# A change to a kernel

A Trainium2 kernel in raw Bass. Each change is traced through the code before it is run; then its result is given, and at the end why.

## The inputs

From the reference program:

~~~python
D_MODEL = 1024
BATCH = 1
SEQ = 512
DEPTH = 2
N_MEM = 256
EPS = 1e-6
MLA_HEADS = 8
MLA_Q_RANK = 384
MLA_KV_RANK = 256
MLA_NOPE = 64
MLA_ROPE = 32
MLA_V = 64
ROPE_BASE = 10000.0
Q_BLOCK = 128
HG_HEADS = 4
HG_KEY = 128
HG_VAL = 128
HG_CHUNK = 64
HG_KW = HG_HEADS * HG_KEY
HG_VW = HG_HEADS * HG_VAL
GM_GROUPS = 4
GM_GROUP_CH = 128
GM_CHUNK = 128
GM_WIDTH = GM_GROUPS * GM_GROUP_CH
X_HEADS = 4
X_HEAD_DIM = D_MODEL // X_HEADS
D_FF = -(-8 * D_MODEL // (3 * 256)) * 256
IN_SIZES = (MLA_Q_RANK, MLA_KV_RANK, MLA_ROPE,
            HG_KW, HG_KW, HG_VW, HG_VW,
            2 * GM_WIDTH,
            3 * D_MODEL)
IN_WIDTH = sum(IN_SIZES)
kernel_name = "hybrid_mla_hgrn2_gmlp_block"
_drawn_inputs = setup_inputs
def setup_inputs(seed: int = 0) -> dict:
    key = jax.random.key(seed)
    ks = iter(jax.random.split(key, 40))
    f32 = jnp.float32
    def w(shape, fan_in):
        return jax.random.normal(next(ks), shape, f32) * fan_in ** -0.5
    def gain(shape):
        return 1.0 + 0.05 * jax.random.normal(next(ks), shape, f32)
    L = DEPTH
    x = jax.random.normal(next(ks), (BATCH, SEQ, D_MODEL), f32)
    mem = jax.random.normal(next(ks), (BATCH, N_MEM, D_MODEL), f32)
    offset = jax.random.randint(next(ks), (BATCH, 1), 0, 1024, dtype=jnp.int32)
    positions = offset + jnp.arange(SEQ, dtype=jnp.int32)[None, :]
    return {
        "x": x, "mem": mem, "positions": positions,
        "mix_norm": gain((L, D_MODEL)),
        "w_in": w((L, D_MODEL, IN_WIDTH), D_MODEL),
        "mla_q_norm": gain((L, MLA_Q_RANK)),
        "mla_w_uq": w((L, MLA_Q_RANK, MLA_HEADS * (MLA_NOPE + MLA_ROPE)), MLA_Q_RANK),
        "mla_kv_norm": gain((L, MLA_KV_RANK)),
        "mla_w_ukv": w((L, MLA_KV_RANK, MLA_HEADS * (MLA_NOPE + MLA_V)), MLA_KV_RANK),
        "hg_lower_bounds": 0.5 * jax.random.normal(next(ks), (L, HG_KW), f32),
        "hg_head_norm": gain((L, HG_VAL)),
        "gm_ln_g": gain((L, GM_WIDTH)),
        "gm_ln_b": 0.02 * jax.random.normal(next(ks), (L, GM_WIDTH), f32),
        "gm_w_s": w((L, GM_GROUPS, GM_CHUNK, GM_CHUNK), GM_CHUNK),
        "gm_b_s": 1.0 + 0.02 * jax.random.normal(next(ks), (L, GM_GROUPS, GM_CHUNK), f32),
        "w_branch_a": w((L, MLA_HEADS * MLA_V, D_MODEL), MLA_HEADS * MLA_V),
        "w_branch_b": w((L, HG_VW, D_MODEL), HG_VW),
        "w_branch_c": w((L, GM_WIDTH, D_MODEL), GM_WIDTH),
        "w_mix_out": w((L, D_MODEL, D_MODEL), D_MODEL),
        "xa_norm": gain((L, D_MODEL)),
        "mem_norm": gain((L, D_MODEL)),
        "xa_w_q": w((L, D_MODEL, D_MODEL), D_MODEL),
        "xa_w_kv": w((L, D_MODEL, 2 * D_MODEL), D_MODEL),
        "xa_w_o": w((L, D_MODEL, D_MODEL), D_MODEL),
        "ffn_norm": gain((L, D_MODEL)),
        "ffn_w_in": w((L, D_MODEL, 2 * D_FF), D_MODEL),
        "ffn_w_out": w((L, D_FF, D_MODEL), D_FF),
        "final_norm": gain((D_MODEL,)),
    }
def setup_inputs(seed=0):
    import zlib
    import numpy as np
    out = dict(_drawn_inputs(seed))
    spreads = {}
    factors = {'mla_q_norm': 8.0,
     'mla_kv_norm': 6.441,
     'hg_lower_bounds': 12.187,
     'gm_ln_g': 3.35,
     'gm_ln_b': 8.0,
     'gm_b_s': 6.175,
     'xa_norm': 8.0,
     'mem_norm': 5.479}
    for name, (base, spread) in spreads.items():
        noise = np.random.default_rng([zlib.crc32(name.encode()), seed]).standard_normal(out[name].shape)
        drawn = base * np.exp(spread * noise) if base else spread * noise
        out[name] = __import__('jax').numpy.asarray(drawn.astype(out[name].dtype))
    for name, factor in factors.items():
        out[name] = (out[name] * factor).astype(out[name].dtype)
    return out
~~~

## The kernel

This version passes the check below. Parts that the changes do not touch are left out, as marked.

~~~python
from contextlib import ExitStack
import numpy as np
import concourse.bass as bass
from concourse import mybir
F32 = mybir.dt.float32
F32R = mybir.dt.float32r
BF16 = mybir.dt.bfloat16
I32 = mybir.dt.int32
ALU = mybir.AluOpType
ACT = mybir.ActivationFunctionType
AX = mybir.AxisListType
P = 128
DM, T, L, NM = 1024, 512, 2, 256
EPS = 1e-6
KT = DM // P
TT = T // P
QR, KVR, NOPE, ROPE, VD, HA = 384, 256, 64, 32, 64, 8
HG, CH = 4, 64
NCH = T // CH
XH, XD = 4, 256
FF = 2816
FT = FF // P
O_CQ, O_CKV = 0, QR
O_KR = O_CKV + KVR
O_HQ = O_KR + ROPE
O_HF, O_HI, O_HG = O_HQ + 512, O_HQ + 1024, O_HQ + 1536
O_GU = O_HQ + 2048
O_GV = O_GU + 512
O_GATE = O_GV + 512
NEG = -1e30
VECS = [("mix_norm", 8, L), ("final_norm", 8, 1), ("xa_norm", 8, L), ("mem_norm", 8, L), ("ffn_norm", 8, L), ("mla_q_norm", 3, L),
        ("mla_kv_norm", 2, L), ("hg_head_norm", 1, L), ("gm_ln_g", 4, L), ("gm_ln_b", 4, L),
        ("hg_lower_bounds", 4, L)]
VROW, VCUR, VN = {}, {}, {}
_r = _c = 0
for _n, _k, _l in VECS:
    VROW[_n], VCUR[_n], VN[_n] = _r, _c, _k
    _r += _k * _l
    _c += _k
VROWS, VCOLS = _r, _c
LEVELS = [32, 16, 8, 4, 2, 1]
NL = len(LEVELS)
CUM, SUF = NL, NL + 1
C_ID, C_TRI, C_IDB, C_NEGB, C_SEG = 0, P, 2 * P, 5 * P // 2, 3 * P
C_MASK = C_SEG + (NL + 2) * P
C_FREQ = C_MASK + (NL + 1) * P
CCOLS = C_FREQ + 2
TABLES = 5
# ... lines 49 to 63 left out
    same = s // CH == t // CH
    c[:, C_SEG + CUM * P:C_SEG + (CUM + 1) * P] = same & (s <= t)
    c[:, C_SEG + SUF * P:C_SEG + (SUF + 1) * P] = same & (s > t)
    c[:, C_MASK + NL * P:C_MASK + (NL + 1) * P] = np.eye(P)
    freq = (10000.0 ** (-np.arange(0, ROPE, 2) / ROPE)).astype(np.float32)
    c[NOPE:NOPE + half, C_FREQ] = freq
    c[NOPE + half:NOPE + ROPE, C_FREQ] = freq
    c[NOPE:NOPE + half, C_FREQ + 1] = -1.0
    c[NOPE + half:NOPE + ROPE, C_FREQ + 1] = 1.0
    return c
def plan():
    u = lambda name, j=0: ("u", name, j)
    p = [u("gv", 0), ("norm", "mix"), ("angle", 0), u("gv", 1), ("lb",), u("gv", 2), ("angle", 1), u("gv", 3), u("hf", 0), ("gm_sum",), ("gm_ws",)]
    p += [u("gu", 0), ("gm_mean",), u("gu", 1), ("gm_var",), ("f_1", 0), u("gu", 2), ("f_2", 0), ("angle", 2), u("gu", 3), ("angle", 3)]
    p += [u("hi", 0), ("f_3", 0), ("gm_vt",), ("angle", 4), u("hq", 0), ("sin",), ("gm_mix",), u("hg", 0), ("hg_vt", 0)]
    for h in range(HG):
        n = h + 1
        more = n < HG
        nxt = [u("hq", n), u("hf", n), u("hi", n), u("hg", n)] if more else [u("cq", 0), u("cq", 1), u("cq", 2), u("gate_b", 0)]
        p += [("hg_lf", h), u("gate_c", 2 * h)]
        p += [("hg_exp", h, 0), nxt[0], u("y_c", 2 * h), ("hg_attn", h, 0), u("gate_c", 2 * h + 1), ("hg_state", h, 0)]
        p += ([("hg_norm", h - 1)] if h else []) + [("hg_exp", h, 1), nxt[1], ("hg_out", h, 0)] + ([("hg_ob", h - 1)] if h else [])
        p += [u("y_c", 2 * h + 1)] + ([("f_1", n)] if more else [])
        p += [("hg_attn", h, 1), nxt[2], ("hg_state", h, 1)] + ([("f_2", n)] if more else []) + [nxt[3], ("hg_out", h, 1)]
        p += [("f_3", n), ("hg_vt", n)] if more else []
    p += [("cq_split",), u("ckv", 0), ("hg_norm", HG - 1), ("norm_q",), u("ckv", 1), ("hg_ob", HG - 1), u("kr"), ("kr_swap",), u("q", 0), ("norm_kv",)]
    p += [("kr_rot",), ("q_swap", 0), u("k", 0), ("q_rot", 0), u("v"), u("gate_b", 1)]
    for h in range(HA):
        p += [("mla_s", h), u("y_b", h)]
        if h + 1 < HA:
            p += [u("q", h + 1), ("q_swap", h + 1), u("k", h + 1), ("mla_t", h), ("q_rot", h + 1)]
            p += [u("gate_b", h + 2) if h + 2 < HA else u("gate_a", 0), ("mla_v", h)]
        else:
            p += [u("gate_a", 1), ("mla_t", h), ("mla_v", h)]
    for j in range(8):
        p += ([u("gate_a", j)] if j > 1 else []) + ([("mem_1",)] if j == 4 else [("mem",)] if j == 6 else []) + [u("y_a", j)]
    p += [u("xk", 0), u("xk", 1)] + [u("mix", j) for j in range(8)]
    p += [u("xk", 2), u("xk", 3), ("norm", "xa"), u("xq", 0), u("xq", 1), u("xq", 2), ("x_s", 0), u("xq", 3), u("xk", 4)]
    p += [("x_s", 1), ("x_t", 0), u("xk", 5)] + [u("xv", j) for j in range(4)] + [("x_t", 1), u("xq", 4), ("x_v", 0)]
    p += [u("xq", 5), u("xk", 6), ("x_s", 2), ("x_v", 1), u("xk", 7), u("xq", 6), ("x_t", 2), u("xq", 7), u("xv", 4), ("x_s", 3)]
    p += [u("xv", 5), u("xv", 6), u("xv", 7), ("x_t", 3), ("x_v", 2), ("x_v", 3)]
    p += [u("xo", j) for j in range(8)]
    for j in range(FT):
        p += [u("fg", j)] + ([("norm", "ffn")] if j == 0 else []) + [u("fu", j)]
    p += [u("fo", j) for j in range(24)]
    return p
PLAN = plan()
READERS_PLAN = list(PLAN)
for _s in (("norm", "mix"), ("norm", "ffn")):
    _i = READERS_PLAN.index(_s)
    READERS_PLAN[_i - 1:_i + 1] = [_s, READERS_PLAN[_i - 1]]
UNITS = [s[1:] for s in PLAN if s[0] == "u"]
UNIT_AT = {s: n for n, s in enumerate(UNITS)}
NU = len(UNITS)
FO_KT = [8, 8, 6]
GATES = [u for u in UNITS if u[0][:5] == "gate_"]
GATE_AT = {u: i for i, u in enumerate(GATES)}
Y_OF = [("y_" + u[0][-1], u[1]) for u in GATES]
NS, NR = 4, 3
LEFT_OUT = UNIT_AT[("k", 4)]
PLACE = [n + (n >= LEFT_OUT) for n in range(NU)]
assert (NU + 1) % NS == 0 and (NU + 1) % NR == 0
def user(place):
    return place - (place >= LEFT_OUT)
def freed(n):
    places = [PLACE[n] + NS] + ([PLACE[n] + 1 + NS] if PLACE[n] + 1 == LEFT_OUT else [])
    return [user(q) for q in places if q != LEFT_OUT and user(q) < NU]
P_OFF = [0, 128, 384, 768]
PT_OFF = [0, 512, 896, 1152]
def shape_of(name, j):
    if name == "cq" or name == "ckv":
        return KT, P
    if name == "kr":
        return KT, NOPE + ROPE
    if name in ("y_a", "y_b", "y_c"):
        return 4, P
    if name == "q":
        return QR // P, NOPE + ROPE
    if name == "k":
        return KVR // P, NOPE
    if name == "v":
        return KVR // P, HA * VD
    if name == "xv":
        return 2, 512
    if name == "fo":
        return FO_KT[j % 3], P
    return KT, P
def build(nc, a, out, known):
    counted = {"mark": {}, "base": {}, "total": {}, "bank": {}, "last": {}}
# ... lines 153 to 155 left out
    with ExitStack() as ctx:
        sems = {}
        def sem(name):
            if name not in sems:
                sems[name] = ctx.enter_context(nc.semaphore(name))
            return sems[name]
        for e in ("tensor", "vector", "scalar", "gpsimd"):
            sem(e + "_done")
        def did(engine, *step):
            count[engine] = count.get(engine, 0) + 1
            counted["mark"][step] = (engine, phase[0], count[engine])
            return sem(engine + "_done"), 1
        def after(l, *step):
            engine, of, n = mark.get(step, ("tensor", "before", 1))
            s = sem(engine + "_done")
            if of == "before":
                return s, n
            b, t = base.get(engine, 1), total.get(engine, 1)
            if of == "after":
                return s, b + L * t + n
            if phase[0] == "after":
                return s, b + (L - 1) * t + n
            return s, l * t + (b + n)
        def own(l, engine):
            n = count.get(engine, 0)
            s = sem(engine + "_done")
            if phase[0] == "before":
                return s, n
            b, t = base.get(engine, 1), total.get(engine, 1)
            return (s, l * t + (b + n)) if phase[0] == "layer" else (s, b + L * t + n)
        def before(l, *step):
            engine, _, n = mark.get(step, ("tensor", "before", 1))
            b, t = base.get(engine, 1), total.get(engine, 1)
            return sem(engine + "_done"), l * t + max(b + n - t, 1)
        def earlier(l, engine):
            b, t = base.get(engine, 1), total.get(engine, 1)
            return sem(engine + "_done"), l * t + b
        def starts(engine):
            phase[0] = "before"
            count[engine] = 0
        def layers(engine):
            counted["base"][engine] = count[engine]
            phase[0] = "layer"
            count[engine] = 0
        def ends(engine):
            counted["total"][engine] = count[engine]
            phase[0] = "after"
            count[engine] = 0
        TILE = 2048
        start = (nc.sbuf_base + 31) // 32 * 32
        def at(name, tile, shape, dt=F32):
            return nc.alloc_sbuf_tensor_at(name, shape, dt, offset=start + int(tile * TILE))
        xT = at("xT", 0, [P, KT, T])
        hH = at("hH", 8, [P, KT, T], F32R)
        hL = at("hL", 16, [P, KT, T], F32R)
        raw = at("raw", 24, [P, NR, 1024])
        wH = at("wH", 30, [P, NS, 1024], F32R)
        wL = at("wL", 38, [P, NS, 1024], F32R)
# ... lines 214 to 217 left out
        ident = at("ident", 51.75, [P, P])
# ... lines 219 to 222 left out
        vecs = at("vecs", 53, [P, P])
# ... lines 224 to 232 left out
        RA, RB, RC = B0 + 8, B0 + 16, B0 + 24
        gate = at("gate", RC, [P, 2, T])
        ytmp = at("ytmp", RC + 2, [P, T])
        sqs = at("sqs", RC + 3, [P, T])
        sq = at("sq", RC + 4, [P, 2, T])
# ... lines 238 to 241 left out
        W = RC + 8
        rh = at("rh", W + 24.75, [P, T])
        gv = at("gv", B0, [P, 4, T])
# ... lines 245 to 300 left out
        xq = at("xq", W + 6, [P, 2, T])
# ... lines 302 to 313 left out
        rows = at("rows", W, [P, P])
# ... lines 315 to 317 left out
        PS = ctx.enter_context(nc.psum_tensor("PS", [P, 8, 512], F32))
        def bank(*step):
            return PS[:, bank_of.get(step, 0), :]
        def col(name, j=0):
            return cur[:, VCUR[name] + j:VCUR[name] + j + 1]
        block = ctx.enter_context(nc.Block())
        def source(l, name, j):
            def cols(w, lo, n, k0=0, kt=None):
                rows_ = w.shape[1] if kt is None else kt * P
                return w[bass.ds(l, 1), k0:k0 + rows_, lo:lo + n].rearrange("o (k p) n -> p (o k) n", p=P)
# ... lines 328 to 355 left out
        def quarter(n):
            c = slice(n * DM // 4, (n + 1) * DM // 4)
            return xin[:, :, c], a["x"][0].rearrange("(i p) d -> p i d", p=P)[:, :, c]
        per_slot = [sum(1 for q in PLACE if q % NR == s) for s in range(NR)]
        @block.sync
        def _(sp):
            starts("sync")
            sp.dma_start(*quarter(0)).then_inc(sem("x_in0"), 16)
            sp.dma_start(rows[0:VROWS, :], a["vectors"]).then_inc(sem("vectors_in"), 16)
            sp.dma_start(*quarter(1)).then_inc(sem("x_in1"), 16)
            layers("sync")
            with sp.Fori(0, L) as l:
                for n, (name, j) in enumerate(UNITS):
                    kt, m = shape_of(name, j)
                    if PLACE[n] >= NR:
                        sp.wait_ge(*after(l, "lo", user(PLACE[n] - NR)))
                    else:
                        sp.wait_ge(*before(l, "lo", user(PLACE[n] - NR + NU + 1)))
                    if (name, j) == ("cq", 0):
                        sp.sem_inc(sem("cq_slot_free"), 1)
                    dst = raw[:, PLACE[n] % NR, 0:kt * m].rearrange("p (k n) -> p k n", k=kt)
                    if name == "v":
                        src = a["mla_w_ukv"][bass.ds(l, 1)].rearrange("o (k p) (h c) -> p (o k) h c", p=P, c=NOPE + VD)
                        dst = dst.rearrange("p k (h c) -> p k h c", c=VD)
                        for k in range(kt):
                            sp.dma_start(dst[:, k], src[:, k, :, NOPE:NOPE + VD]).then_inc(sem(f"raw_in{PLACE[n] % NR}"), 16)
                    else:
                        sp.dma_start(dst, source(l, name, j)).then_inc(sem(f"raw_in{PLACE[n] % NR}"), 16)
            ends("sync")
        n_v = UNIT_AT[("v", 0)]
        def raw_in(l, n):
            s = PLACE[n] % NR
            extra = 1 if PLACE[n_v] % NR == s else 0
            k = sum(1 for q in PLACE[:n + 1] if q % NR == s) + (1 if extra and n >= n_v else 0)
            return sem(f"raw_in{s}"), l * (16 * (per_slot[s] + extra)) + 16 * k
        @block.gpsimd
        def _(pool):
            starts("gpsimd")
            nc.gpsimd.memset(ones[:], 1.0).then_inc(*did("gpsimd", "ones"))
            for kt in range(KT - 1):
                pool.wait_ge(*after(None, "x0", kt))
                if kt >= 3:
                    pool.wait_ge(*after(None, "sqs", "start", kt - 2))
                nc.gpsimd.tensor_tensor(sqs[:] if kt == 0 else sq[:, kt % 2, :], xT[:, kt, :], xT[:, kt, :], ALU.mult)\
                    .then_inc(*did("gpsimd", "sq", "start", kt))
            layers("gpsimd")
            with pool.Fori(0, L) as l:
                for n, (name, j) in enumerate(UNITS):
                    kt, m = shape_of(name, j)
                    w = kt * m
                    pool.wait_ge(*after(l, "hi", n))
                    s, r = PLACE[n] % NS, PLACE[n] % NR
                    nc.gpsimd.tensor_tensor(wL[:, s, 0:w], raw[:, r, 0:w], wH[:, s, 0:w].bitcast(F32), ALU.subtract).then_inc(*did("gpsimd", "lo", n))
            ends("gpsimd")
        @block.tensor
        def _(pe):
            starts("tensor")
            readers, fresh = [None] * 8, [False] * 8
            turn = [0]
            def take(l, step, reader, keep=False):
                b = 7 if keep else turn[0] % 7
                turn[0] += not keep
                if fresh[b]:
                    pe.wait_ge(*before(l, *last_reader.get(b, ("x0", 0))))
                elif readers[b]:
                    pe.wait_ge(*after(l, *readers[b]))
                fresh[b] = False
                readers[b] = reader
                counted["bank"][step] = b
                return PS[:, b, :]
            pe.wait_ge(sem("ident_in"), 16)
            for kt in range(KT):
                b = take(None, ("x_t", kt), ("x0", kt))
                if kt % 2 == 0:
                    pe.wait_ge(sem(f"x_in{kt // 2}"), 16)
                for i in range(TT):
                    last = nc.tensor.transpose(b[:, i * P:(i + 1) * P], xin[:, i, kt * P:(kt + 1) * P], ident[:])
                last.then_inc(*did("tensor", "x_t", kt))
                if kt == 0:
                    b = take(None, ("vecs_t",), ("vecs",))
                    pe.wait_ge(sem("vectors_in"), 16)
                    nc.tensor.transpose(b[:, 0:VROWS], rows[0:VROWS, :], ident[0:VROWS, 0:VROWS]).then_inc(*did("tensor", "vecs_t"))
            pe.wait_ge(*after(None, "x0", KT - 1))
            pe.wait_ge(*after(None, "vecs"))
            layers("tensor")
            def unit(l, name, j):
                n = UNIT_AT[(name, j)]
                s = PLACE[n] % NS
                kts, m = shape_of(name, j)
                pe.wait_ge(*after(l, "lo", n))
                def product(o, xh, xl, first=True, last=True, key=None, k0=0):
                    for k in range(kts):
                        if name == "gv" and j == 0:
                            pe.wait_ge(sem("mix_h_ready"), l * KT + (k + 1))
                        elif key:
                            pe.wait_ge(*after(l, *key(k)))
                        w0, w1 = wH[:, s, k * m:(k + 1) * m], wL[:, s, k * m:(k + 1) * m]
                        nc.tensor.matmul(o, w0, xh(k0 + k), start=(first and k == 0), stop=False)
                        nc.tensor.matmul(o, w0, xl(k0 + k), start=False, stop=False)
                        ins = nc.tensor.matmul(o, w1, xh(k0 + k), start=False, stop=(last and k == kts - 1))
                    return ins
                me = ("u", name, j)
                tile = lambda t: (lambda k: t[:, k, :])
                from_h = ("gv", "gu", "hq", "hf", "hi", "hg", "cq", "ckv", "kr", "gate_a", "gate_b", "gate_c", "xq", "fg", "fu")
                if name in from_h:
                    key = None
                    if name == "xq" and j == 0:
                        key = lambda k: ("h_lo", "xa", k)
                    if name == "fg" and j == 0:
                        key = lambda k: ("h_lo", "ffn", k)
                    o = take(l, me, ("sc", name, j))[0:m, :]
                    ins = product(o, tile(hH), tile(hL), key=key)
                elif name in ("y_a", "y_b", "y_c"):
                    xh, xl = {"a": (oaH, oaL), "b": (obH, obL), "c": (gcH, gcL)}[name[-1]]
                    key = None
                    if j == 0:
                        key = lambda k: ("o_lo", name[-1], k)
                    ins = product(take(l, me, ("ev", name, j)), tile(xh), tile(xl), key=key)
                elif name == "q":
                    if j == 0:
                        pe.wait_ge(*after(l, "cq_lo", 2))
                    ins = product(take(l, me, ("ev", name, j))[0:m, :], tile(cqH), tile(cqL))
# ... lines 478 to 523 left out
            with pe.Fori(0, L) as l:
# ... lines 525 to 527 left out
                for step in PLAN:
# ... lines 529 to 531 left out
                    elif kind == "norm":
                        which = step[1]
                        o = take(l, ("nrm", which), ("std", which))
                        pe.wait_ge(*after(l, "sqs", which))
                        nc.tensor.matmul(o, ones[:], sqs[:], start=True, stop=True).then_inc(*did("tensor", "nrm", which))
                        if which == "ffn":
# ... lines 538 to 694 left out
                    elif kind == "x_s":
                        h = step[1]
                        pe.wait_ge(*after(l, "ev", "xk", 2 * h + 1))
                        pe.wait_ge(*after(l, "xq_lo", 2 * h + 1))
                        for b in range(2):
                            o = take(l, ("x_s", h, b), ("xp", h, 2 * b + 1))
                            for c in range(2):
                                i = 2 * b + c
                                for d in range(2):
# ... lines 704 to 708 left out
                                    ins = nc.tensor.matmul(r, q_lo, k_hi, start=False, stop=(d == 1))
                            ins.then_inc(*did("tensor", "x_s", h, b))
                    elif kind == "x_t":
                        h = step[1]
                        for kb in range(2):
                            o = take(l, ("x_t", h, kb), ("xpt", h, kb))
                            for i in range(TT):
                                if kb == 0:
                                    pe.wait_ge(*after(l, "xpn", h, i))
                                ins = nc.tensor.transpose(o[:, i * P:(i + 1) * P], xp[:, h % 2, i, kb * P:(kb + 1) * P], ident[:])
                            ins.then_inc(*did("tensor", "x_t", h, kb))
                    elif kind == "x_v":
                        h = step[1]
# ... lines 722 to 741 left out
            for i, g in [(0, 0), (1, 0), (2, 0), (3, 0), (0, 1), (1, 1), (2, 1), (3, 1)]:
                if (i, g) == (TT - 1, 1):
                    o = take(None, ("nrm", "final"), ("std", "final"), keep=True)
                    pe.wait_ge(*after(None, "sqs", "final"))
                    for q in range(TT):
                        ins = nc.tensor.matmul(o[:, q:q + 1], sqs[:, q * P:(q + 1) * P], ones[:, 0:1], start=True, stop=True)
# ... lines 748 to 752 left out
                ins.then_inc(*did("tensor", "out_t", i, g))
        @block.scalar
        def _(act):
            starts("scalar")
            act.dma_start(ident[:], a["consts"][:, C_ID:C_ID + P]).then_inc(sem("ident_in"), 16)
            act.dma_start(*quarter(2)).then_inc(sem("x_in2"), 16)
            act.dma_start(*quarter(3)).then_inc(sem("x_in3"), 16)
            def high(l, which, j, gain_):
                nc.scalar.activation(hH[:, j, :], xT[:, j, :], ACT.Copy, scale=gain_).then_inc(*did("scalar", "h_hi", which, j))
            def square_of(l, which, j):
                nc.scalar.activation(sqs[:] if j == 0 else sq[:, j % 2, :], xT[:, j, :], ACT.Square)\
                    .then_inc(*did("scalar", "sq", which, j))
            for kt in range(KT):
                act.wait_ge(*after(None, "x_t", kt))
                nc.scalar.activation(xT[:, kt, :], bank("x_t", kt), ACT.Copy).then_inc(*did("scalar", "x0", kt))
                if kt == KT - 1:
                    continue
                if kt == 0:
                    act.wait_ge(*after(None, "vecs"))
                act.wait_ge(*own(None, "scalar"))
                high(None, "start", kt, vecs[:, VROW["mix_norm"] + kt:VROW["mix_norm"] + kt + 1])
            for t, c0 in ((tri[:], C_TRI), (freq, C_FREQ), (mask[:].rearrange("p n t -> p (n t)"), C_MASK),
                          (identB[:].bitcast(F32), C_IDB), (negB[:].bitcast(F32), C_NEGB)):
                act.dma_start(t, a["consts"][:, c0:c0 + t.shape[-1]]).then_inc(sem("tables_in"), 16)
            layers("scalar")
            def split(l, n):
                kt, m = shape_of(*UNITS[n])
                w = kt * m
                act.wait_ge(*raw_in(l, n))
                if PLACE[n] >= NS:
                    nm, j = UNITS[user(PLACE[n] - NS)]
                    act.wait_ge(*after(l, "u", nm, TT - 1 if nm == "v" else j))
                else:
                    act.wait_ge(*before(l, "u", *UNITS[user(PLACE[n] - NS + NU + 1)]))
                nc.scalar.activation(wH[:, PLACE[n] % NS, 0:w], raw[:, PLACE[n] % NR, 0:w], ACT.Copy).then_inc(*did("scalar", "hi", n))
            def residual(l, j, which, last_unit):
                act.wait_ge(*after(l, "ev", last_unit, j))
                high(l, which, j, col({"mix": "mix_norm", "xa": "xa_norm", "ffn": "ffn_norm"}[which], j))
                if j >= 3:
                    act.wait_ge(*after(l, "sqs", which, j - 2))
                square_of(l, which, j)
            def root(l, which):
                act.wait_ge(*after(l, "nrm", which))
                nc.scalar.activation(rh[:], bank("nrm", which), ACT.Sqrt, scale=1.0 / DM, bias=EPS).then_inc(*did("scalar", "std", which))
            with act.Fori(0, L) as l:
                for n in range(NS):
                    split(l, n)
                act.wait_ge(*earlier(l, "vector"))
                high(l, "mix_last", KT - 1, col("mix_norm", KT - 1))
                square_of(l, "mix_last", KT - 1)
                act.dma_start(gws[:], a["gm_w_s"][bass.ds(l, 1)].rearrange("o g t s -> t (o g) s")).then_inc(sem("gws_in"), 16)
                act.dma_start(gbs[:].rearrange("p g t -> p (g t)"),
                              a["gm_b_s"].rearrange("l g t -> l (g t)")[bass.ds(l, 1), :].broadcast_to([P, T]))\
                    .then_inc(sem("gbs_in"), 16)
                act.dma_start(pos[NOPE:NOPE + ROPE, :], a["positions"].broadcast_to([ROPE, T])).then_inc(sem("pos_in"), 16)
                act.dma_start(seg[:], a["consts"][:, C_SEG:C_SEG + (NL + 2) * P]).then_inc(sem("seg_in"), 16)
                for step in READERS_PLAN:
                    kind = step[0]
                    if kind == "u":
                        name, j = step[1:]
                        n = UNIT_AT[(name, j)]
                        me = ("u", name, j)
                        for q in freed(n):
                            split(l, q)
                        if name in ("gv", "gu"):
                            act.wait_ge(*after(l, "sc", name, j))
                            t = (gv if name == "gv" else gu)[:, j, :]
                            nc.scalar.activation(t, t, ACT.Gelu).then_inc(*did("scalar", "ev", name, j))
                        elif name in ("hq", "hg"):
                            act.wait_ge(*after(l, "sc", name, j))
                            t = (hq if name == "hq" else hsg)[:, j % 2, :]
                            nc.scalar.activation(t, t, ACT.Silu).then_inc(*did("scalar", "ev", name, j))
                        elif name == "hf":
                            act.wait_ge(*after(l, "sc", name, j))
                            nc.scalar.activation(t0[:], t2[:], ACT.Abs).then_inc(*did("scalar", "f_abs", j))
                            act.wait_ge(*own(l, "scalar"))
                            nc.scalar.activation(t0[:], t0[:], ACT.Exp, scale=-1.0).then_inc(*did("scalar", "f_exp", j))
                            act.wait_ge(*own(l, "scalar"))
                            nc.scalar.activation(t1[:], t0[:], ACT.Ln, bias=1.0).then_inc(*did("scalar", "f_ln", j))
                        elif name[:5] == "gate_":
                            i = GATE_AT[(name, j)]
                            act.wait_ge(*after(l, "sc", name, j))
                            nc.scalar.activation(gate[:, i % 2, :], gate[:, i % 2, :], ACT.Sigmoid).then_inc(*did("scalar", "ev", name, j))
                        elif name in ("cq", "ckv"):
                            act.wait_ge(*after(l, "sc", name, j))
                            src = cq[:, j, 0, :] if name == "cq" else ckv[:, j, :]
                            if name == "cq":
                                s_ = sqs[:] if j == 0 else sq[:, j % 2, :]
                            else:
                                s_ = ytmp[:] if j == 0 else csq[:]
                                if j == 0:
                                    act.wait_ge(*after(l, "norm_q_sum"))
                                    act.wait_ge(*after(l, "ev", "y_c", 7))
                            nc.scalar.activation(s_, src, ACT.Square).then_inc(*did("scalar", "ev", name, j))
                            if name == "ckv":
                                nc.scalar.activation(ckH[:, j, :], src, ACT.Copy, scale=col("mla_kv_norm", j)).then_inc(*did("scalar", "ckv_hi", j))
                        elif name == "k":
                            if j < 2:
                                act.wait_ge(*after(l, "kr_roped"))
                                nc.scalar.activation(mk[64:96, j % 2, :], kro[64:96, :], ACT.Copy).then_inc(*did("scalar", "k_rope", j))
                        elif name == "v":
                            for i in range(TT):
                                act.wait_ge(*after(l, "u", name, i))
                                if i == 0:
                                    act.wait_ge(*after(l, "rkt_r"))
                                nc.scalar.activation(mv[:, i, :], bank("u", name, i), ACT.Copy, scale=rkt[:, i:i + 1]).then_inc(*did("scalar", "ev", name, i))
                        elif name == "xk":
                            act.wait_ge(*after(l, *me))
                            nc.scalar.activation(xkH[:, j, :], bank(*me)[:, 0:NM], ACT.Copy).then_inc(*did("scalar", "xk_hi", j))
                        elif name == "xv":
                            if j % 4 == 3:
                                act.wait_ge(*after(l, *me))
                                if j == 3:
                                    act.wait_ge(*after(l, "u", "mix", 7))
                                for i in range(2):
                                    nc.scalar.activation(xvH[:, i, (j // 4) * 512:(j // 4 + 1) * 512], bank("xv", j // 4, i), ACT.Copy)\
                                        .then_inc(*did("scalar", "xv_hi", j // 4, i))
                        elif name == "xq":
                            act.wait_ge(*after(l, "sc", "xq", j))
                            nc.scalar.activation(xqH[:, j, :], xq[:, j % 2, :], ACT.Copy).then_inc(*did("scalar", "xq_hi", j))
                        elif name == "fg":
                            act.wait_ge(*after(l, "sc", name, j))
# ... lines 875 to 1025 left out
                    elif kind == "mem":
                        for k in range(KT):
                            act.wait_ge(*after(l, "m_t", k // 2))
                            nc.scalar.activation(mH[:, k, :], bank("m_t", k // 2)[:, (k % 2) * NM:(k % 2 + 1) * NM], ACT.Copy,
                                                 scale=col("mem_norm", k)).then_inc(*did("scalar", "m_hi", k))
                    elif kind == "x_s":
                        h = step[1]
                        act.wait_ge(*after(l, "xp_max", h))
                        if h >= 2:
                            act.wait_ge(*after(l, "x_t", h - 2, 1))
                        for i in range(TT):
                            nc.scalar.activation(xp[:, h % 2, i, :], bank("x_s", h, i // 2)[:, (i % 2) * NM:(i % 2 + 1) * NM], ACT.Exp,
                                                 scale=float(XD) ** -0.5, bias=smx[:, h % 2, 1, i:i + 1],
                                                 accum_out=smx[:, h % 2, 2, i:i + 1]).then_inc(*did("scalar", "xp", h, i))
                    elif kind == "x_t":
# ... lines 1041 to 1043 left out
                        for kb in range(2):
                            act.wait_ge(*after(l, "x_t", h, kb))
                            nc.scalar.activation(xptH[:, h % 2, kb, :], bank("x_t", h, kb), ACT.Copy).then_inc(*did("scalar", "xpt_hi", h, kb))
                    elif kind == "x_v":
                        h = step[1]
                        for d in range(2):
                            act.wait_ge(*after(l, "x_v", h, d))
                            nc.scalar.activation(xoH[:, 2 * h + d, :], bank("x_v", h, d), ACT.Copy).then_inc(*did("scalar", "xo_hi", 2 * h + d))
                    if kind == "u" and step[1] == "y_a":
                        j = step[2]
                        act.wait_ge(*after(l, "acc", "y_a", j))
                        nc.scalar.activation(mgH[:, j, :], acc[:, j, :], ACT.Copy).then_inc(*did("scalar", "mg_hi", j))
                    if kind == "u" and step[1] == "fu":
                        j = step[2]
                        act.wait_ge(*after(l, "ev", "fu", j))
                        nc.scalar.activation(fH[:, j, :], fm[:, j % 2, :], ACT.Copy).then_inc(*did("scalar", "f_hi", j))
            ends("scalar")
            for kt in range(KT):
                act.wait_ge(*after(None, "ev", "fo", KT - 1) if kt == KT - 1 else (sem("mix_h_ready"), L * KT + kt + 1))
                if kt == KT - 1:
                    nc.scalar.activation(sq[:, kt % 2, :], xT[:, kt, :], ACT.Square).then_inc(*did("scalar", "sq", "final"))
                nc.scalar.activation(xT[:, kt, :], xT[:, kt, :], ACT.Copy, scale=vecs[:, VROW["final_norm"] + kt:VROW["final_norm"] + kt + 1])\
                    .then_inc(*did("scalar", "final_g", kt))
# ... lines 1067 to 1070 left out
            for i in range(TT):
                act.wait_ge(*after(None, "out_t", i, 0))
                nc.scalar.activation(otok[:, i, 0:512], bank("out_t", i, 0), ACT.Copy, scale=rft[:, i:i + 1]).then_inc(*did("scalar", "otok", i, 0))
            for i in range(TT):
                act.wait_ge(*after(None, "otok", i, 0))
# ... lines 1076 to 1079 left out
        def _(dve):
            starts("vector")
            V = nc.vector
            dve.wait_ge(*after(None, "vecs_t"))
            V.tensor_copy(vecs[:, 0:VROWS], bank("vecs_t")[:, 0:VROWS]).then_inc(*did("vector", "vecs"))
            dve.wait_ge(*after(None, "vecs"))
            V.tensor_copy(cur[:, VCUR["mix_norm"]:VCUR["mix_norm"] + KT], vecs[:, VROW["mix_norm"]:VROW["mix_norm"] + KT])\
                .then_inc(*did("vector", "cur", "start"))
            def low_x(l, which, j, hi, gain_):
                dve.wait_ge(*after(l, "h_hi", hi, j))
                V.scalar_tensor_tensor(out=hL[:, j, :], in0=xT[:, j, :], scalar=gain_, in1=hH[:, j, :].bitcast(F32),
                                       op0=ALU.mult, op1=ALU.subtract)\
                    .then_inc(*((sem("mix_h_ready"), 1) if which == "mix" else did("vector", "h_lo", which, j)))
            def add_square(l, which, j, sq_of, last=False):
                if j < 1:
                    return
                dve.wait_ge(*after(l, "sq", sq_of, j))
                dve.wait_ge(*own(l, "vector"))
                V.tensor_tensor(sqs[:], sqs[:], sq[:, j % 2, :], ALU.add).then_inc(
                    *(did("vector", "sqs", which) if last else did("vector", "sqs", which, j)))
            for kt in range(KT - 1):
                low_x(None, "mix", kt, "start", vecs[:, VROW["mix_norm"] + kt:VROW["mix_norm"] + kt + 1])
                add_square(None, "start", kt, "start")
            layers("vector")
            def residual(l, name, j, which, step):
                dve.wait_ge(*after(l, *step))
                V.tensor_tensor(xT[:, j, :], xT[:, j, :], bank(*step) if name != "fo" else bank("fo", j), ALU.add)\
                    .then_inc(*did("vector", "ev", name, j))
                g = {"mix": "mix_norm", "xa": "xa_norm", "ffn": "ffn_norm"}[which]
                for k in ([j - 1] if j else []) + ([KT - 1] if j == KT - 1 and which != "mix" else []):
                    low_x(l, which, k, which, col(g, k))
                    add_square(l, which, k, which, last=(k == KT - 1))
            def mean_sum(l, k):
                dve.wait_ge(*after(l, "ev", "gv", k))
                dve.wait_ge(*own(l, "vector"))
                V.tensor_tensor(gsum[:], gv[:, 0, :] if k == 1 else gsum[:], gv[:, k, :], ALU.add).then_inc(
                    *(did("vector", "gm_mean_sum") if k == 3 else did("vector", "gm_ms", k)))
            def normed(l, me, dst, src, scale):
                V.tensor_tensor(dst, src, scale, ALU.mult).then_inc(*did("vector", *me))
            def low(l, dst, src, hi, waits, *step):
                dve.wait_ge(*after(l, *waits))
                V.tensor_tensor(dst, src, hi.bitcast(F32), ALU.subtract).then_inc(*did("vector", *step))
            def angle_op(k):
                r = slice(NOPE, NOPE + ROPE)
# ... lines 1124 to 1142 left out
            with dve.Fori(0, L) as l:
# ... lines 1144 to 1150 left out
                for step in READERS_PLAN:
# ... lines 1152 to 1156 left out
                    elif kind == "lb":
                        R = VROW["hg_lower_bounds"]
                        lay = lambda t, k: t[:, 4 * k:4 * k + 4]
                        raw_lb = vecs[:, R:R + 4 * L]
                        top = lbw[:, 7, 0:4]
                        dve.wait_ge(*after(None, "vecs"))
                        V.tensor_copy(top, lay(raw_lb, 0)).then_inc(*did("vector", "lb_t"))
                        for k in range(1, L):
# ... lines 1165 to 1167 left out
                        for k in range(L):
                            V.tensor_tensor(lay(lbw[:, 0], k), lay(raw_lb, k), top, ALU.subtract).then_inc(
                                *(did("vector", "lb_shift") if k == L - 1 else did("vector", "lb_s", k)))
                        dve.wait_ge(*after(l, "lb_exp"))
# ... lines 1172 to 1224 left out
                            V.tensor_tensor(gwT[:, g, :], bank("gm_ws")[:, g * P:(g + 1) * P], tri[:], ALU.mult)\
# ... lines 1226 to 1384 left out
                            V.tensor_copy(cur[:, VCUR["mix_norm"]:VCUR["mix_norm"] + KT], vecs[:, bass.ds(l * KT + (VROW["mix_norm"] + KT), KT)])\
# ... lines 1386 to 1397 left out
                                V.tensor_reduce(mx[:, 2 * b:2 * b + 2], bank("x_s", h, b).rearrange("p (i k) -> p i k", i=2), AX.X, ALU.max)\
# ... lines 1399 to 1536 left out
def kernel(**inputs):
# ... lines 1538 to 1543 left out
    for _ in range(3):
        nc = bacc.Bacc("TRN2", target_bir_lowering=False, num_devices=1, dynamic_dma_scratch_size=1024)
        a = {name: nc.dram_tensor("in_" + name, v.shape, mybir.dt.from_np(v.dtype), kind="ExternalInput").ap()
             for name, v in arrays.items()}
        out = nc.dram_tensor("out", (1, T, DM), F32, kind="ExternalOutput").ap()
# ... lines 1549 to 1552 left out
~~~

## The check

Each version is built for the chip and then run in the instruction-level simulator with its race detector on. The run must end, and the outputs must be finite and agree with the reference within bounds. A version can fail by a data race, a semaphore race, a deadlock, NaN or inf, wrong values, a read of memory that it has not written, or a refusal by the build. The simulator fills memory that was never written with NaN and refuses most reads of bytes that still belong to an earlier tile. The race detector takes semaphore waits and drains, with what follows from them, as order. Queue order serves between TensorE's matmuls and transposes, except in the row-tile case below; on another engine it does not order a compute instruction's write after an earlier compute instruction's read, whatever the distance. It also counts as data races, when nothing orders them, two engines on one PSUM bank and 32-partition quadrant, reads included; two matmuls from different row tiles of one tiling mode into one bank and quadrant; and two Pool instructions in which different Q7 cores both read or both write the same 16 partitions, the cores being counted from each operand's start partition. A wait on an engine's compute instruction covers its earlier compute instructions. Most reads of SBUF or PSUM bytes last written under another tensor's name are refused, padding included.

## Change 1, to the kernel above

~~~diff
--- before.py
+++ after.py
@@ -73,7 +73,7 @@
     return c
 def plan():
     u = lambda name, j=0: ("u", name, j)
-    p = [u("gv", 0), ("norm", "mix"), ("angle", 0), u("gv", 1), ("lb",), u("gv", 2), ("angle", 1), u("gv", 3), u("hf", 0), ("gm_sum",), ("gm_ws",)]
+    p = [u("gv", 0), u("gv", 1), ("norm", "mix"), ("angle", 0), ("lb",), u("gv", 2), ("angle", 1), u("gv", 3), u("hf", 0), ("gm_sum",), ("gm_ws",)]
     p += [u("gu", 0), ("gm_mean",), u("gu", 1), ("gm_var",), ("f_1", 0), u("gu", 2), ("f_2", 0), ("angle", 2), u("gu", 3), ("angle", 3)]
     p += [u("hi", 0), ("f_3", 0), ("gm_vt",), ("angle", 4), u("hq", 0), ("sin",), ("gm_mix",), u("hg", 0), ("hg_vt", 0)]
     for h in range(HG):
@@ -98,20 +98,21 @@
     for j in range(8):
         p += ([u("gate_a", j)] if j > 1 else []) + ([("mem_1",)] if j == 4 else [("mem",)] if j == 6 else []) + [u("y_a", j)]
     p += [u("xk", 0), u("xk", 1)] + [u("mix", j) for j in range(8)]
-    p += [u("xk", 2), u("xk", 3), ("norm", "xa"), u("xq", 0), u("xq", 1), u("xq", 2), ("x_s", 0), u("xq", 3), u("xk", 4)]
+    p += [u("xk", 2), u("xk", 3), u("xq", 0), ("norm", "xa"), u("xq", 1), u("xq", 2), ("x_s", 0), u("xq", 3), u("xk", 4)]
     p += [("x_s", 1), ("x_t", 0), u("xk", 5)] + [u("xv", j) for j in range(4)] + [("x_t", 1), u("xq", 4), ("x_v", 0)]
     p += [u("xq", 5), u("xk", 6), ("x_s", 2), ("x_v", 1), u("xk", 7), u("xq", 6), ("x_t", 2), u("xq", 7), u("xv", 4), ("x_s", 3)]
     p += [u("xv", 5), u("xv", 6), u("xv", 7), ("x_t", 3), ("x_v", 2), ("x_v", 3)]
     p += [u("xo", j) for j in range(8)]
     for j in range(FT):
-        p += [u("fg", j)] + ([("norm", "ffn")] if j == 0 else []) + [u("fu", j)]
+        p += [u("fg", j), u("fu", j)] + ([("norm", "ffn")] if j == 0 else [])
     p += [u("fo", j) for j in range(24)]
     return p
 PLAN = plan()
 READERS_PLAN = list(PLAN)
-for _s in (("norm", "mix"), ("norm", "ffn")):
-    _i = READERS_PLAN.index(_s)
-    READERS_PLAN[_i - 1:_i + 1] = [_s, READERS_PLAN[_i - 1]]
+for _s, _n in (("mix", 2), ("xa", 1), ("ffn", 2)):
+    _i = READERS_PLAN.index(("norm", _s))
+    READERS_PLAN[_i - _n:_i + 1] = [("norm", _s)] + READERS_PLAN[_i - _n:_i]
+TWINS = {("gv", 0): ("gv", 1), ("fg", 0): ("fu", 0)}
 UNITS = [s[1:] for s in PLAN if s[0] == "u"]
 UNIT_AT = {s: n for n, s in enumerate(UNITS)}
 NU = len(UNITS)
@@ -392,12 +393,6 @@
         def _(pool):
             starts("gpsimd")
             nc.gpsimd.memset(ones[:], 1.0).then_inc(*did("gpsimd", "ones"))
-            for kt in range(KT - 1):
-                pool.wait_ge(*after(None, "x0", kt))
-                if kt >= 3:
-                    pool.wait_ge(*after(None, "sqs", "start", kt - 2))
-                nc.gpsimd.tensor_tensor(sqs[:] if kt == 0 else sq[:, kt % 2, :], xT[:, kt, :], xT[:, kt, :], ALU.mult)\
-                    .then_inc(*did("gpsimd", "sq", "start", kt))
             layers("gpsimd")
             with pool.Fori(0, L) as l:
                 for n, (name, j) in enumerate(UNITS):
@@ -425,29 +420,48 @@
                 return PS[:, b, :]
             pe.wait_ge(sem("ident_in"), 16)
             for kt in range(KT):
-                b = take(None, ("x_t", kt), ("x0", kt))
+                b = PS[:, kt, :]
+                counted["bank"][("x_t", kt)] = kt
                 if kt % 2 == 0:
                     pe.wait_ge(sem(f"x_in{kt // 2}"), 16)
+                if kt == KT - 1:
+                    pe.wait_ge(*after(None, "vecs"))
                 for i in range(TT):
                     last = nc.tensor.transpose(b[:, i * P:(i + 1) * P], xin[:, i, kt * P:(kt + 1) * P], ident[:])
                 last.then_inc(*did("tensor", "x_t", kt))
                 if kt == 0:
-                    b = take(None, ("vecs_t",), ("vecs",))
+                    counted["bank"][("vecs_t",)] = KT - 1
                     pe.wait_ge(sem("vectors_in"), 16)
-                    nc.tensor.transpose(b[:, 0:VROWS], rows[0:VROWS, :], ident[0:VROWS, 0:VROWS]).then_inc(*did("tensor", "vecs_t"))
-            pe.wait_ge(*after(None, "x0", KT - 1))
-            pe.wait_ge(*after(None, "vecs"))
+                    nc.tensor.transpose(PS[:, KT - 1, 0:VROWS], rows[0:VROWS, :], ident[0:VROWS, 0:VROWS]).then_inc(*did("tensor", "vecs_t"))
             layers("tensor")
+            def twins(l, one, other):
+                us = [(u, PLACE[UNIT_AT[u]] % NS, take(l, ("u", *u), ("sc", *u))) for u in (one, other)]
+                for u in (one, other):
+                    pe.wait_ge(*after(l, "lo", UNIT_AT[u]))
+                for k0 in range(0, KT, 2):
+                    for n, (u, s, o) in enumerate(us):
+                        for k in (k0, k0 + 1):
+                            if n == 0:
+                                pe.wait_ge(*((sem("mix_h_ready"), l * KT + (k + 1)) if u[0] == "gv" else after(l, "h_lo", "ffn", k)))
+                            w0, w1 = wH[:, s, k * P:(k + 1) * P], wL[:, s, k * P:(k + 1) * P]
+                            nc.tensor.matmul(o, w0, hH[:, k, :], start=(k == 0), stop=False)
+                            nc.tensor.matmul(o, w0, hL[:, k, :], start=False, stop=False)
+                            ins = nc.tensor.matmul(o, w1, hH[:, k, :], start=False, stop=(k == KT - 1))
+                        if k == KT - 1:
+                            ins.then_inc(*did("tensor", "u", *u))
             def unit(l, name, j):
+                if (name, j) in TWINS.values():
+                    return
+                if (name, j) in TWINS:
+                    twins(l, (name, j), TWINS[(name, j)])
+                    return
                 n = UNIT_AT[(name, j)]
                 s = PLACE[n] % NS
                 kts, m = shape_of(name, j)
                 pe.wait_ge(*after(l, "lo", n))
                 def product(o, xh, xl, first=True, last=True, key=None, k0=0):
                     for k in range(kts):
-                        if name == "gv" and j == 0:
-                            pe.wait_ge(sem("mix_h_ready"), l * KT + (k + 1))
-                        elif key:
+                        if key:
                             pe.wait_ge(*after(l, *key(k)))
                         w0, w1 = wH[:, s, k * m:(k + 1) * m], wL[:, s, k * m:(k + 1) * m]
                         nc.tensor.matmul(o, w0, xh(k0 + k), start=(first and k == 0), stop=False)
@@ -461,8 +475,6 @@
                     key = None
                     if name == "xq" and j == 0:
                         key = lambda k: ("h_lo", "xa", k)
-                    if name == "fg" and j == 0:
-                        key = lambda k: ("h_lo", "ffn", k)
                     o = take(l, me, ("sc", name, j))[0:m, :]
                     ins = product(o, tile(hH), tile(hL), key=key)
                 elif name in ("y_a", "y_b", "y_c"):
@@ -762,15 +774,12 @@
             def square_of(l, which, j):
                 nc.scalar.activation(sqs[:] if j == 0 else sq[:, j % 2, :], xT[:, j, :], ACT.Square)\
                     .then_inc(*did("scalar", "sq", which, j))
-            for kt in range(KT):
-                act.wait_ge(*after(None, "x_t", kt))
-                nc.scalar.activation(xT[:, kt, :], bank("x_t", kt), ACT.Copy).then_inc(*did("scalar", "x0", kt))
-                if kt == KT - 1:
-                    continue
-                if kt == 0:
-                    act.wait_ge(*after(None, "vecs"))
-                act.wait_ge(*own(None, "scalar"))
+            for kt in range(KT - 1):
+                act.wait_ge(*after(None, "x0", kt))
                 high(None, "start", kt, vecs[:, VROW["mix_norm"] + kt:VROW["mix_norm"] + kt + 1])
+                if kt >= 3:
+                    act.wait_ge(*after(None, "sqs", "start", kt - 2))
+                square_of(None, "start", kt)
             for t, c0 in ((tri[:], C_TRI), (freq, C_FREQ), (mask[:].rearrange("p n t -> p (n t)"), C_MASK),
                           (identB[:].bitcast(F32), C_IDB), (negB[:].bitcast(F32), C_NEGB)):
                 act.dma_start(t, a["consts"][:, c0:c0 + t.shape[-1]]).then_inc(sem("tables_in"), 16)
@@ -795,11 +804,13 @@
                 act.wait_ge(*after(l, "nrm", which))
                 nc.scalar.activation(rh[:], bank("nrm", which), ACT.Sqrt, scale=1.0 / DM, bias=EPS).then_inc(*did("scalar", "std", which))
             with act.Fori(0, L) as l:
-                for n in range(NS):
+                for n in range(2):
                     split(l, n)
                 act.wait_ge(*earlier(l, "vector"))
                 high(l, "mix_last", KT - 1, col("mix_norm", KT - 1))
                 square_of(l, "mix_last", KT - 1)
+                for n in range(2, NS):
+                    split(l, n)
                 act.dma_start(gws[:], a["gm_w_s"][bass.ds(l, 1)].rearrange("o g t s -> t (o g) s")).then_inc(sem("gws_in"), 16)
                 act.dma_start(gbs[:].rearrange("p g t -> p (g t)"),
                               a["gm_b_s"].rearrange("l g t -> l (g t)")[bass.ds(l, 1), :].broadcast_to([P, T]))\
@@ -1097,9 +1108,14 @@
                 dve.wait_ge(*own(l, "vector"))
                 V.tensor_tensor(sqs[:], sqs[:], sq[:, j % 2, :], ALU.add).then_inc(
                     *(did("vector", "sqs", which) if last else did("vector", "sqs", which, j)))
-            for kt in range(KT - 1):
-                low_x(None, "mix", kt, "start", vecs[:, VROW["mix_norm"] + kt:VROW["mix_norm"] + kt + 1])
-                add_square(None, "start", kt, "start")
+            for kt in range(KT + 1):
+                if kt < KT:
+                    dve.wait_ge(*after(None, "x_t", kt))
+                    V.tensor_copy(xT[:, kt, :], bank("x_t", kt)).then_inc(*did("vector", "x0", kt))
+                k = kt - 1
+                if 0 <= k < KT - 1:
+                    low_x(None, "mix", k, "start", vecs[:, VROW["mix_norm"] + k:VROW["mix_norm"] + k + 1])
+                    add_square(None, "start", k, "start")
             layers("vector")
             def residual(l, name, j, which, step):
                 dve.wait_ge(*after(l, *step))
~~~

### Trace

1. Hunks in order.
   - `plan()`: `gv 1` moves ahead of norm "mix", `xq 0` ahead of norm "xa", `fu 0` ahead of norm "ffn".
   - `READERS_PLAN`: each norm is put back in front of two, one and two units. `TWINS` is new.
   - Pool: the seven start squares into `sqs`/`sq` are gone.
   - Tensor start: `x_t kt` goes to bank kt and `vecs_t` to bank 7. The `take` calls and two closing waits (`x0 7`, `vecs`) are gone.
   - `twins` interleaves two units over two banks. `unit` returns early for the second of a pair.
   - Scalar start: `x0` copies are gone and squares are added. In the loop, splits 2 and 3 move after `mix_last`.
   - Vector start: `x0` copies are added, skewed by one against `low_x`/`add_square`.

2. Plans. The mix index is 2, so the slice [0:3] becomes norm, gv 0, gv 1. For xa, norm comes before xq 0. For ffn, norm comes before fg 0, fu 0. The order of units is unchanged, because only norm and angle entries are crossed, so `UNITS`, `PLACE`, `freed` and LEFT_OUT keep their values. gv 0 and gv 1 have places 0 and 1, hence weight slots 0 and 1. fg 0 and fu 0 are neighbours, so their slots differ mod 4.

3. Start banks. The tensor engine writes bank 0 (`x_t 0`), bank 7 (`vecs_t`), then banks 1 to 6, and waits for `vecs` before `x_t 7` rewrites bank 7. Vector waits for `vecs_t`, copies from `bank("vecs_t")` = bank 7, and increments. Its `x0 kt` waits for `x_t kt`, and no transpose writes a bank while it is being read. A PSUM-to-SBUF copy by Vector is legal.

4. Can the dropped `x0 7` wait let layer 0 write a bank still being read? `turn` is now 0 at the layer, so gv 0 takes bank 0 and gv 1 bank 1. If `fresh` is set for the layer (its setting is left out), the first take waits on `before`, at l = 0 `max(b + n - t, 1)`, which need not cover an `x0`.
   - The first matmul waits for `mix_h_ready` ≥ 1, incremented by `low_x 0`. Vector's order is vecs, cur, x0 0, x0 1, low_x 0, so `x0 0` and `x0 1` are covered.
   - Bank 1 is first written after `mix_h_ready` ≥ 2, also enough.
   - Bank 2 and later come after the k = 7 wait, `mix_h_ready` ≥ 8. The start gives seven increments (kt 0 to 6). The eighth belongs to the layer's k = 7 product, whose call is left out; it follows all `x0` on Vector. Banks 2 to 7 are free by then. This closes.

5. Start squares, run by hand. Scalar at kt waits for `x0 kt`, makes `hH kt`, and squares into `sqs` (0), sq[1], sq[0], and so on. At kt = 3 it rewrites sq[1] after `sqs start 1`; at kt = 6 it rewrites sq[0] after `sqs start 4`. Vector's kt = 2 iteration does x0 2, low_x 1, add 1, so `sqs start 1` does not need Scalar's kt = 3. At kt = 4 Scalar needs `sqs start 2`, done in Vector's iteration 3, which needs only square 2. At kt = 7 Vector does x0 7, low_x 6, add 6; kt = 8 does nothing, since k = 7 fails the test. No cycle.

6. Same-engine reads on Vector. The Trainium skill says on the VectorE page that a following Vector operation is not made safe by the drain. `low_x k` reads `xT k`, written by Vector's own `x0 k`, but it waits for `h_hi start k`, which Scalar issued after waiting for `x0 k`. The gain in `vecs` is older than `x0`, and is covered. The in-place sum waits for `own`, which includes the previous add; add 1 reads `sqs` from square 0, covered by the wait for square 1.

7. Layer entry on Scalar. `earlier(l, "vector")` at l = 0 is Vector's base, which now contains `x0 7`. `high(mix_last)` and the square of `xT 7` into sq[1] follow it, and sq[1]'s last reader `sqs start 5` is in that base. Splits 0 and 1 run before it and write `wH` slots 0 and 1. The base of `xin` is left out. If it lies in the working area, its writers follow `earlier`, or Vector's own `x0 7`, which implies `x_t 7`. An overlap with `wH` cannot be tested on the printed lines.

8. Base counts. The Pool base falls from 8 to 1. Sync waits for `l*t + max(1 + n - t, 1)`, at l = 1 t + 1, which is the last `lo` of layer 0. That is at least as late as needed, and reachable, because no layer-0 load depends on it. At l = 0 it is 1, the memset. `ones` is read by tensor after `lo` waits, which cover the memset. The tensor base stays 9 and Scalar goes from 15 to 14, both carried through `base`.

9. `twins`. Both `lo` waits come first. Does that deadlock in layer 0? Scalar gives splits 0 and 1 before anything else, then `mix_last`, and then 2 and 3; of these, the `lo` waits of twins need only splits 0 and 1. For ffn, `fu 0` is split at the step of xo 5, before norm "ffn". Trips: k0 = 0 gives gv 0 k = 0, 1 then gv 1 k = 0, 1; k0 = 6 gives the last waits (l·8 + 7 and l·8 + 8), and each unit increments at k = 7. `start` is set only at k = 0, in separate banks, so the interleaved groups clear nothing of each other. All four shapes are (8, 128), matching `k * P`. The second unit reads the same `hH`/`hL` k behind the first unit's wait on the same queue.

10. Readers and norms. Tensor runs twins, then `nrm mix`, which waits on `sqs mix` from Vector. Scalar takes `root` first, then gv 0 with its split of place 4 waiting for `u gv 0`. Vector's gv scaling follows norm. The tensor engine does not need a scaled gv before nrm: three takes fit in seven banks. The same holds for fg 0, fu 0, nrm, whose banks were last used by earlier xo units or older ones. For xa, `xq 0` waits for `h_lo xa k`, given by Vector's residual without norm. The body under `if which == "ffn"` is left out.

11. `sqs` reuse. Tensor reads it later than before, but later writers such as cq 0's square and the xo residual squares run on Scalar after `root`, which waited for `nrm`. The table DMAs are now issued after `x0 6` instead of `x_t 7`; tables that outlive the start would not lie over `xin`, though some offsets are left out.

12. Weighing: no fault was found in the printed lines. The riskiest new access is the layer-0 write of banks 0 to 2 without the old closing waits; it is closed by `pe.wait_ge` on `mix_h_ready`, whose increments follow Vector's `x0` copies. The remaining risk is hidden placement of `xin` and the left-out ffn lines. The forecast is a pass.

Verdict before the run: it passes the check (chance of passing: 84 in 100).

### Result

The version passed the check.

## Why change 1 passed

A near version failed with a data race:

~~~text
PsumBankConflict: PSUM bank conflict (core 0): DVE READ(PS) and the earlier Activation READ(PS) both use PSUM bank 0, partitions 0-31, and nothing orders them: the earlier instruction is Activation instruction #4 and engine DVE is only synchronized with Activation instructions through #0.
Prior Instruction I-9977 : ACT Activation wait:S[tensor_done]>=1 out=[dt.float32@sqs_74_set:[[512, 128], [1, 512]]] in=[dt.float32@PS_set:[[4096, 128], [1, 512]], 0, 1, 0] func=ActivationFunctionType.Square  update:S[scalar_done]++1
[cut]
~~~

From that version to this one:

~~~diff
--- before.py
+++ after.py
@@ -776,12 +776,9 @@
                     .then_inc(*did("scalar", "sq", which, j))
             for kt in range(KT - 1):
-                act.wait_ge(*after(None, "x_t", kt))
+                act.wait_ge(*after(None, "x0", kt))
+                high(None, "start", kt, vecs[:, VROW["mix_norm"] + kt:VROW["mix_norm"] + kt + 1])
                 if kt >= 3:
                     act.wait_ge(*after(None, "sqs", "start", kt - 2))
-                nc.scalar.activation(sqs[:] if kt == 0 else sq[:, kt % 2, :], bank("x_t", kt), ACT.Square).then_inc(*did("scalar", "sq", "start", kt))
-                if kt == 0:
-                    act.wait_ge(*after(None, "vecs"))
-                nc.scalar.activation(hH[:, kt, :], bank("x_t", kt), ACT.Copy, scale=vecs[:, VROW["mix_norm"] + kt:VROW["mix_norm"] + kt + 1])\
-                    .then_inc(*did("scalar", "h_hi", "start", kt))
+                square_of(None, "start", kt)
             for t, c0 in ((tri[:], C_TRI), (freq, C_FREQ), (mask[:].rearrange("p n t -> p (n t)"), C_MASK),
                           (identB[:].bitcast(F32), C_IDB), (negB[:].bitcast(F32), C_NEGB)):
@@ -1112,12 +1109,12 @@
                 V.tensor_tensor(sqs[:], sqs[:], sq[:, j % 2, :], ALU.add).then_inc(
                     *(did("vector", "sqs", which) if last else did("vector", "sqs", which, j)))
-            for kt in range(KT):
-                dve.wait_ge(*after(None, "x_t", kt))
-                V.tensor_copy(xT[:, kt, :], bank("x_t", kt)).then_inc(*did("vector", "x0", kt))
-                if kt < KT - 1:
-                    dve.wait_ge(*after(None, "h_hi", "start", kt))
-                    V.scalar_tensor_tensor(out=hL[:, kt, :], in0=bank("x_t", kt), scalar=vecs[:, VROW["mix_norm"] + kt:VROW["mix_norm"] + kt + 1],
-                                           in1=hH[:, kt, :].bitcast(F32), op0=ALU.mult, op1=ALU.subtract).then_inc(sem("mix_h_ready"), 1)
-                    add_square(None, "start", kt, "start")
+            for kt in range(KT + 1):
+                if kt < KT:
+                    dve.wait_ge(*after(None, "x_t", kt))
+                    V.tensor_copy(xT[:, kt, :], bank("x_t", kt)).then_inc(*did("vector", "x0", kt))
+                k = kt - 1
+                if 0 <= k < KT - 1:
+                    low_x(None, "mix", k, "start", vecs[:, VROW["mix_norm"] + k:VROW["mix_norm"] + k + 1])
+                    add_square(None, "start", k, "start")
             layers("vector")
             def residual(l, name, j, which, step):
~~~

The riskiest new access is the start read of the `x_t` banks. In this version only Vector reads them: `V.tensor_copy(xT[:, kt, :], bank("x_t", kt))`, after its wait on `x_t`. Scalar starts with `act.wait_ge(*after(None, "x0", kt))`, and both `high` and `square_of` read `xT` in SBUF.

In the near version Scalar waited on `x_t` and ran `ACT.Square` on `bank("x_t", kt)`, while Vector waited on the same `x_t` and copied the same bank. The message names that Square, released by `tensor_done` >= 1, against a DVE read of bank 0, partitions 0-31. The DVE instruction is likely the `tensor_copy`, since the later `scalar_tensor_tensor` waited on `h_hi`. Both were reads, yet nothing ordered them. The deciding rule is in the check, in the message and on the Trainium skill's PSUM page: two engines on one bank and quadrant collide, reads included.

Bank reuse holds too. Bank 7 is rewritten by `x_t 7` only after `vecs`. Without the closing waits, layer 0 reaches bank 0 after `mix_h_ready` >= 1 and bank 1 after >= 2. Vector's order puts `x0 0` and `x0 1` before `low_x 0`. The wait for 8 needs an increment from inside the layer, after every `x0`, and precedes the remaining banks.

On a chip. No chip run of this version is shown, and a pass in the simulator leaves that open.

The trace in hindsight. The forecast was right. Step 4 decided it for bank reuse, with step 3 for bank 7. The recount gives Pool base 1, tensor 9, Scalar 15 to 14, and seven start increments. Step 3 only touched the place where the near version broke: it checked writes against reads, and never asked whether a second engine reads the start banks. Step 5's "waits for `x0 kt`" holds the needed fact without drawing that conclusion. Steps 4, 7, 10 and 11 leaned on left-out lines: the setting of `fresh`, the k = 7 call, the base of `xin`, the ffn body and table offsets. The pass settles these for the simulator check only.

To carry over. When evacuation of a PSUM bank moves to another engine, list every reader of that bank, and check that two engines waiting on the same matmul or transpose do not both read it; have the second wait for the first, or read the SBUF copy.
